# A change to a kernel

A Trainium2 kernel in raw Bass. Each change is traced through the code before it is run; then its result is given, and at the end why.

## The inputs

From the reference program:

~~~python
D_MODEL = 1024
BATCH = 1
SEQ = 512
DEPTH = 2
N_MIXERS = 2
N_NSA_LAYERS = (DEPTH + 1) // 2
N_HGRN_LAYERS = DEPTH // 2
NSA_HEADS = 16
NSA_KV_GROUPS = 4
NSA_GROUP_SIZE = NSA_HEADS // NSA_KV_GROUPS
NSA_HEAD_DIM = D_MODEL // NSA_HEADS
NSA_Q_DIM = NSA_HEADS * NSA_HEAD_DIM
NSA_KV_DIM = NSA_KV_GROUPS * NSA_HEAD_DIM
NSA_IN_DIM = NSA_Q_DIM + 6 * NSA_KV_DIM + 3 * NSA_HEADS
CMP_BLOCK = 32
CMP_STRIDE = 16
SEL_BLOCK = 64
N_SELECT = 8
WINDOW = 512
Q_BLOCK = 32
FORCED_SCORE = 1.0e4
REL_BUCKETS = 32
REL_MAX_DISTANCE = 1024
HGRN_EXPAND = 128
HGRN_HEADS = D_MODEL // HGRN_EXPAND
HGRN_KEY_DIM = HGRN_EXPAND
HGRN_VALUE_DIM = D_MODEL // HGRN_HEADS
HGRN_F_DIM = HGRN_HEADS * HGRN_KEY_DIM
HGRN_IN_DIM = 2 * HGRN_F_DIM + 2 * D_MODEL
HGRN_CHUNK = 32
MOE_GROUPS = 4
MOE_EXPERTS_PER_GROUP = 4
MOE_EXPERTS = MOE_GROUPS * MOE_EXPERTS_PER_GROUP
MOE_TOP_K = 2
MOE_FF = 512
MOE_ROW_BLOCK = 128
NORM_EPS = 1e-6
HEAD_DIM = 64
D_FF = 2752
A_HEADS = 6
A_WIDTH = 384
def setup_inputs(seed=0):
    out = dict(first_inputs(seed))
    for name, value in second_inputs(seed + 1).items():
        if name != "x":
            out[name + "_2"] = value
    return out
def setup_inputs(seed=0):
    import zlib
    import numpy as np
    out = dict(_drawn_inputs(seed))
    spreads = {}
    factors = {'norm_g': 3.33,
     'nsa_q_gain': 8.0,
     'nsa_k_gain': 8.0,
     'nsa_cmp_pe': 6.578,
     'hgrn_lower_bounds': 7.655,
     'hgrn_out_gain': 6.9,
     'ffn1_norm_2': 3.292,
     'rwkv_a0_2': 2.866,
     'rwkv_k_k_2': 8.0,
     'rwkv_k_a_2': 4.81,
     'rwkv_ln_w_2': 5.805,
     'rwkv_ln_b_2': 8.0,
     'rwkv_vres_mu_2': 44.427,
     'rwkv_v0_2': 67.989,
     'dsa_kv_norm_2': 8.0,
     'ffn2_norm_2': 4.671,
     'final_norm_2': 22.117}
    for name, (base, spread) in spreads.items():
        noise = np.random.default_rng([zlib.crc32(name.encode()), seed]).standard_normal(out[name].shape)
        drawn = base * np.exp(spread * noise) if base else spread * noise
        out[name] = jnp.asarray(drawn.astype(out[name].dtype))
    for name, factor in factors.items():
        out[name] = (out[name] * factor).astype(out[name].dtype)
    return out
~~~

## The kernel

This version passes the check below. Parts that the changes do not touch are left out, as marked.

~~~python
from contextlib import ExitStack
from itertools import chain
import numpy as np
import concourse.bass as bass
from concourse import mybir
ALU = mybir.AluOpType
ACT = mybir.ActivationFunctionType
F32 = mybir.dt.float32
F32R = mybir.dt.float32r
I32 = mybir.dt.int32
AX = mybir.AxisListType.X
NEG = -1.0e30
# ... lines 13 to 15 left out
SLOT = 4096
ARENA = 26240
# ... lines 18 to 23 stand in the diff
         ("vmu", 1), ("w0", 6), ("a0", 6), ("lora", 768), ("kk", 6), ("ka", 6), ("rk", 6), ("lnw", 6),
# ... lines 25 to 49 left out
    def mark(self, *key):
        self.n += self.step
        if key:
            self.table[key] = self.n
        return self.sem, self.step
    def also(self, *key):
        self.table[key] = self.n
    def at(self, *key):
        return self.sem, self.table[key] if self.final else 0
# ... lines 59 to 61 left out
    def wait_ge(self, sem, value):
        if value > self.known.get(id(sem), 0):
            self.known[id(sem)] = value
            self.e.wait_ge(sem, value)
    def chain(self):
        self.wait_ge(self.sem, self.n)
class Count:
    def op(self, *args, **kw):
        return self
    then_inc = wait_ge = dma_start = indirect_dma_start = matmul = transpose = activation = op
# ... lines 72 to 81 left out
    def take(self, key, *ends):
        i = self.n % len(self.bufs)
        self.n += 1
        self.place[key], self.before_it[key], self.ends[i] = i, self.ends[i], ends
        return self.bufs[i]
    def buf(self, key):
        return self.bufs[self.place.get(key, 0)]
    def before(self, key):
        return [signal.at(*event) for signal, *event in self.before_it[key]]
# ... lines 91 to 93 left out
def by_halves(x):
    return x.rearrange("p (a b) -> p b a", a=2)
def by_pairs(x):
    return x.rearrange("p (b a) -> p a b", a=2)
def in_halves(x):
    return x.rearrange("p (a b) -> p a b", a=2)
# ... lines 100 to 110 left out
def build(nc, T, out):
    ctx = ExitStack()
    with ctx:
# ... lines 114 to 117 left out
        def both(name, n):
            with nc.sbuf_tensor(name, [128, n], F32) as a:
                pass
            return a, sb(name + "_r", [128, n], F32R)
        slot_bufs = [sb(f"slot{i}", [128, SLOT])[:, :] for i in range(NSLOT)]
        xT = sb("xT", [128, 8, 512])
        hflat, hflat_r = both("hT", 4096)
        hT, hTr = (x[:, :].rearrange("p (k t) -> p k t", k=8) for x in (hflat, hflat_r))
# ... lines 126 to 129 left out
        modv = sb("modv", [128, 4, 24])
# ... lines 131 to 133 left out
        which = sb("which", [128, 32])[:, 0:6]
        arena, arena_r = both("arena", ARENA)
        psum = [ctx.enter_context(nc.psum_tensor(f"ps{i}", [128, 512], F32)) for i in range(8)]
# ... lines 137 to 143 stand in the diff
        consts_in, x_in, inputs_in = (Signal(sem(n), 16) for n in ("consts_in", "x_in", "inputs_in"))
# ... lines 145 to 149 left out
        rows_out = [Signal(sem(f"rows_out{i}"), 16) for i in range(2)]
        combined = [Signal(sem(f"combined{i}"), 16) for i in range(8)]
# ... lines 152 to 167 left out
            def take(self, key, *ends):
                return all_banks.take((self.stage, key), *ends)
            def buf(self, key):
                return all_banks.buf((self.stage, key))
            def before(self, key):
                return all_banks.before((self.stage, key))
# ... lines 174 to 183 left out
            def r(self, *shape):
                self.at += -self.at % 64
                return self.f(*shape, of=arena_r)
            def f(self, *shape, of=arena):
                n = int(np.prod(shape))
                assert self.at + n <= self.end, (self.at, n, self.end)
                ap = of[:, self.at:self.at + n]
                self.at += n
                if len(shape) == 2:
                    ap = ap.rearrange("p (a b) -> p a b", a=shape[0])
                if len(shape) == 3:
                    ap = ap.rearrange("p (a b c) -> p a b c", a=shape[0], b=shape[1])
                return ap
# ... lines 197 to 199 left out
        def cn(name):
            o, w = COFF[name]
            return const[:, o:o + w]
        ident, ones, blk = cn("ident"), cn("ones"), cn("blk")
# ... lines 204 to 262 left out
        def lin3_pe(p, c, ps, pieces, name, count, rh, rl, end, kt=8, ready=None, first=0, stacked=False):
# ... lines 264 to 305 left out
        def tok3_pe(p, c, ps, pieces, name, width, rh, rl, end, ready=None):
# ... lines 307 to 324 left out
        def busy_pe(p, bank, count):
            for _ in range(count):
                p.matmul(bank, ident, const[:, 0:bank.shape[-1]], start=True, stop=True, skip_group_check=True)
# ... lines 328 to 339 left out
        def rms_act(a, name, ps, m, dst, bias=None, split=False):
# ... lines 341 to 476 left out
        early, late = adas[0:4], adas[4:]
# ... lines 478 to 533 left out
        ar = Arena()
        Rb = ar.f(16, 512)
        pre.slices = [(arena[:, 4096 + i * SLOT:4096 + (i + 1) * SLOT], weights_in[NSLOT + i]) for i in range(4)]
        ar = Arena(20480)
        pre.sq, pre.rs, pre.tmp = [ar.f(512), ar.f(512)], ar.f(512), [ar.f(512), ar.f(512)]
# ... lines 539 to 541 left out
        pre.ps = Banks("pre")
# ... lines 543 to 637 left out
        ar = Arena()
        ar.at = 8192
        nsa.hl = Arena().r(8, 512)
        nsa.q = ar.f(8, 512)
        nsa.ks, nsa.kw = ar.f(2, 512), ar.f(2, 512)
# ... lines 643 to 648 left out
        mark = ar.at
# ... lines 650 to 654 left out
        nsa.ps = Banks("nsa")
# ... lines 656 to 851 left out
        ar.at = mark
        att = Stage("att")
        att.scores = ring([ar.f(2, 512) for _ in range(4)])
        att.turned = ring([ar.f(2, 512) for _ in range(3)])
# ... lines 856 to 858 left out
        att.ps = banks(0, 1, 2, 3, 4, 5)
        att.ada = banks(6)
        att.out = banks(7)
        att.lo = arena_r[:, 8192:12288].rearrange("p (k t) -> p k t", k=8)
# ... lines 863 to 981 left out
        def att_dve(v, cuts):
# ... lines 983 to 1022 left out
            def scale(u):
# ... lines 1024 to 1106 left out
        def res_dve(v, m, gate, moe):
            edge(dve, m.name)
            route_early_dve(v, moe)
            for i in range(8):
# ... lines 1111 to 1116 left out
                v.scalar_tensor_tensor(out=in_halves(xT[:, i, :]), in0=by_pairs(m.ps.buf((m.name, "out", i))),
                                       scalar=gate[:, i:i + 1],
                                       in1=in_halves(xT[:, i, :]), op0=ALU.mult, op1=ALU.add).then_inc(*dve.mark(m.name, "out", i))
        def moe_plan(l, resid):
# ... lines 1121 to 1127 left out
            m.first, m.second = banks(3), banks(4)
# ... lines 1129 to 1131 left out
            m.ext = [ar.f(SLOT) for _ in range(4)]
            m.rows = by4(m.ext[2])
            m.lg = ar.f(4, 20)
            m.root, m.rs, m.warm = ar.f(4), ar.f(4), ar.f(1)
# ... lines 1136 to 1142 stand in the diff
            m.row_end = lambda t4, hf: (act if t4 else dve).at(m.name, "row", t4, hf)
# ... lines 1144 to 1152 left out
            m.Lt = arena_r[:, ar.at:ar.at + 1024].rearrange("p (a b) -> p a b", a=8)
            assert ar.at + 1024 <= 5 * 4096
            m.xg = [ar.f(1024) for _ in range(2)]
            m.xh, m.xl = ([hflat_r[:, o:o + 1024] for o in (h, 2048 + h)] for h in (0, 1024))
            m.gsb = [ar.f(512) for _ in range(2)]
            m.spare = arena[:, ar.at:ar.at + 512]
# ... lines 1159 to 1164 stand in the diff
            m.steps = [[(t - 1, part, j) for part in range(2) for j in range(4) if 0 <= t - 1 < NB]
# ... lines 1166 to 1168 left out
            m.w = ring(list(zip(slot_bufs + m.ext[0:3], weights_in)))
            m.ps = Banks(m.name)
            m.yd = yrow[l]
            m.l = l
            return m
        def moe_sp(s, m):
# ... lines 1175 to 1200 left out
            for eng in (pe, act, dve):
                sp.wait_ge(*eng.at(n, "cuts used"))
# ... lines 1203 to 1260 left out
        def moe_pe(p, m):
# ... lines 1262 to 1303 left out
            pe.wait_ge(*dve.at(n, "first block"))
# ... lines 1305 to 1339 left out
            def up(b):
                xh, xl = m.xh[b % 2], m.xl[b % 2]
                for side, end in ((0, (act, n, "silu", b)), (1, (dve, n, "gated", b))):
# ... lines 1343 to 1345 left out
                    for j in range(4):
# ... lines 1347 to 1351 left out
                        for u in range(2):
                            k, cs = 2 * j + u, slice(u * 512, u * 512 + 512)
                            ks = slice(k * 128, k * 128 + 128)
                            p.matmul(bank, xh[:, ks], by_halves(hi[:, cs]), start=k == 0, stop=False, skip_group_check=True)
                            p.matmul(bank, xl[:, ks], by_halves(hi[:, cs]), start=False, stop=False, skip_group_check=True)
                            t = p.matmul(bank, xh[:, ks], by_halves(lo[:, cs]), start=False, stop=k == 7, skip_group_check=True)
# ... lines 1358 to 1364 stand in the diff
                pe.wait_ge(*dve.at(n, "a lo", b))
                for k in range(4):
# ... lines 1367 to 1370 left out
                    ks = slice(k * 128, k * 128 + 128)
                    for hf in range(2):
                        cs = slice(hf * 512, hf * 512 + 512)
                        p.matmul(bank[hf], ah[:, ks], by_halves(hi[:, cs]), start=k == 0, stop=False, skip_group_check=True)
                        p.matmul(bank[hf], al[:, ks], by_halves(hi[:, cs]), start=False, stop=False, skip_group_check=True)
# ... lines 1376 to 1385 stand in the diff
                    up(t - 1)
                if t == 1:
# ... lines 1388 to 1407 stand in the diff
            n = m.name
# ... lines 1409 to 1412 left out
        def route_tile_act(a, m, k):
            n = m.name
            act.wait_ge(*m.resid(k))
            a.activation(m.h[:, k, :], xT[:, k, :], ACT.Identity, scale=Acol[:, m.j, k:k + 1]).then_inc(*act.mark(n, "h", k))
            if k > 1:
                act.wait_ge(*pool.at(n, "sum", k - 2))
            a.activation(m.sq[k % 2], xT[:, k, :], ACT.Square).then_inc(*act.mark(n, "sq", k))
# ... lines 1420 to 1431 left out
        def moe_act(a, m, norm=None, cuts=None):
# ... lines 1433 to 1442 left out
            act.wait_ge(*pe.at(n, "cuts used"))
# ... lines 1444 to 1446 left out
            act.wait_ge(*dve.at(n, "second less first"))
            a.activation(m.w2, m.d, ACT.Exp).then_inc(*act.mark(n, "second exp"))
            act.wait_ge(*dve.at(n, "factor"))
            for t4 in range(1, 4):
                for hf in range(2):
                    act.wait_ge(*pe.at(n, "row", t4, hf))
                    a.activation(m.rows[:, t4, hf * 512:hf * 512 + 512], m.rps.buf((t4, hf)), ACT.Copy,
                                 scale=m.rs[:, t4:t4 + 1]).then_inc(*act.mark(n, "row", t4, hf))
            def turned(b, hf):
                return ps.buf(("x", b, hf)) if b else (m.first if hf else m.second).buf(("x", hf))
            def x_hi(b):
                if b > 1:
                    act.wait_ge(*pe.at(n, "used", b - 2, 1, 3))
# ... lines 1460 to 1468 left out
            def silu(b):
                if b > 1:
                    act.wait_ge(*pe.at(n, "a turned", b - 2))
                act.wait_ge(*pe.at(n, "used", b, 0, 3))
                a.activation(m.gsb[b % 2], ps.buf(("up", b, 0)), ACT.Silu).then_inc(*act.mark(n, "silu", b))
            def y(b):
                act.wait_ge(*pe.at(n, "y", b))
                if b > 1:
                    act.wait_ge(*rows_out[b % 2].at(n, b - 2))
                for hf in range(2):
                    a.activation(m.ysb[b % 2][:, hf * 512:hf * 512 + 512], ps.buf(("y", b, hf)), ACT.Copy) \
                        .then_inc(*act.mark(n, "y", b, hf))
# ... lines 1481 to 1486 stand in the diff
                for i in range(len(m.steps[t])):
# ... lines 1488 to 1498 stand in the diff
                    if i == 9 and t == NB:
# ... lines 1500 to 1516 stand in the diff
                for dt in range(8):
                    norm_act(a, norm, dt)
        def route_early_dve(v, m):
            n = m.name
            shift = modv[:, m.j, 0:8]
            v.tensor_tensor(m.shifts, m.router, shift.unsqueeze(2).to_broadcast([128, 8, 20]), ALU.mult).then_inc(*dve.mark())
            v.tensor_tensor(m.diag, ident.unsqueeze(1).to_broadcast([128, 8, 128]),
                            shift.unsqueeze(2).to_broadcast([128, 8, 128]), ALU.mult).then_inc(*dve.mark(n, "shift diagonal"))
        def moe_dve(v, m, norm=None, cuts=None):
# ... lines 1526 to 1529 left out
            def tt(o, x, y, op, *key):
                dve.chain()
                v.tensor_tensor(o, x, y, op).then_inc(*dve.mark(*key))
            def ts(o, x, s1, s2, op0, op1, *key):
# ... lines 1534 to 1538 left out
            def stt(o, x, s1, y, op0, op1, *key):
                dve.chain()
                v.scalar_tensor_tensor(out=o, in0=x, scalar=s1, in1=y, op0=op0, op1=op1).then_inc(*dve.mark(*key))
# ... lines 1542 to 1583 left out
            for hf in range(2):
                hs = slice(hf * 512, hf * 512 + 512)
                dve.wait_ge(*act.at(n, "shift row", hf))
                dve.wait_ge(*pe.at(n, "row", 0, hf))
                v.scalar_tensor_tensor(out=m.rows[:, 0, hs], in0=m.rps.buf((0, hf)), scalar=m.rs[:, 0:1],
                                       in1=m.shift_row[:, hs], op0=ALU.mult, op1=ALU.add).then_inc(*dve.mark(n, "row", 0, hf))
            bank = m.second.buf("ranks")
            dve.wait_ge(*pe.at(n, "ranks"))
            rank, iota = bank[:, 0:64].rearrange("p (a e) -> p a e", a=4), cn("iota")
# ... lines 1593 to 1599 left out
            v.tensor_tensor_scan(m.end, ones[:, 0:16], m.nb, 0.0, ALU.mult, ALU.add).then_inc(*dve.mark())
# ... lines 1601 to 1615 left out
            for jj in range(2):
                tt(m.Rt[:, 4 * jj:4 * jj + 4, :], m.Rt[:, 4 * jj:4 * jj + 4, :].bitcast(F32),
                   cn("tid").unsqueeze(2).to_broadcast([128, 4, NB + 1]), ALU.mult)
            tt(m.Lt, iota.unsqueeze(1).to_broadcast([128, 8, 128]), m.lo.unsqueeze(2).to_broadcast([128, 8, 128]), ALU.is_equal,
# ... lines 1620 to 1623 left out
            tt(m.cmpb, iota[:, 0:nx].unsqueeze(2).to_broadcast([128, nx, 16]), m.end.unsqueeze(1).to_broadcast([128, nx, 16]),
               ALU.is_ge)
            reduce(m.ebf, m.cmpb, ALU.add)
# ... lines 1627 to 1632 stand in the diff
                reduce(m.sg, m.ex, ALU.add)
                invert(m.sg)
                dve.wait_ge(*act.at(n, "second exp"))
                ts(m.d, m.w2, 1.0, None, ALU.add, None)
                invert(m.d)
                tt(m.w1, m.d, m.sg, ALU.mult)
                tt(m.w2, m.w2, m.w1, ALU.mult, n, "mix weights")
            def turned(b, hf):
                return ps.buf(("x", b, hf)) if b else (m.first if hf else m.second).buf(("x", hf))
            def x_lo(b):
                for hf in range(2):
                    hs = slice(hf * 512, hf * 512 + 512)
                    dve.wait_ge(*act.at(n, "x hi", b, hf))
                    v.tensor_tensor(m.xl[b % 2][:, hs], turned(b, hf), m.xh[b % 2][:, hs].bitcast(F32),
                                    ALU.subtract).then_inc(*dve.mark(n, "x lo", b, hf))
# ... lines 1648 to 1651 left out
            def gated(b):
                dve.wait_ge(*act.at(n, "silu", b))
                dve.wait_ge(*pe.at(n, "used", b, 1, 3))
                v.tensor_tensor(m.gsb[b % 2], m.gsb[b % 2], ps.buf(("up", b, 1)), ALU.mult) \
                    .then_inc(*dve.mark(n, "gated", b))
            for t in range(NB + 2):
# ... lines 1658 to 1661 left out
                for i in range(len(m.steps[t])):
# ... lines 1663 to 1671 left out
                    if i == 7 and t == 1:
# ... lines 1673 to 1705 stand in the diff
        def moe_pool(g, m):
# ... lines 1707 to 1709 left out
            for b in range(1, NB):
                if b > 2:
                    pool.wait_ge(*pe.at(n, "x turned", b - 2, 1))
# ... lines 1713 to 1727 stand in the diff
        ar = Arena()
# ... lines 1729 to 1732 left out
        ar = Arena(4 * 4096)
        hg.R0, hg.rows = ar.f(2, 8, 128), ar.f(2, 8, 128)
        hg.spans = Arena(5 * 4096).r(1024)
        ar = Arena(5 * 4096 + 1024)
        hg.places = ar.f(320)
        hg.after, hg.diag1 = hg.places[:, 0:128], hg.places[:, 288:320]
# ... lines 1739 to 1743 left out
        ar = Arena(ARENA - 4096)
        hg.hi, hg.kx = [ar.r(4, 128) for _ in range(2)], [ar.f(512) for _ in range(2)]
        hg.AT, hg.ke, hg.sq, hg.St = ar.f(512), ar.f(384), ar.f(512), [ar.f(128) for _ in range(3)]
        hg.X = [hflat[:, i * 2048:i * 2048 + 2048] for i in range(2)]
        hg.cuts = Cuts("hgrn", [rows_job(T["hgrn"][i], 512) for i in range(4)]
                       + [tiles_job(T["hgrn"][4 + i]) for i in range(4)])
        hg.ps = Banks("hgrn")
# ... lines 1751 to 1771 left out
        def hg_sums_pe(p, m):
# ... lines 1773 to 1784 stand in the diff
            pe.wait_ge(*act.at("hgrn", "x rows"))
            for t4 in range(4):
# ... lines 1787 to 1808 stand in the diff
            v.tensor_tensor(hg.lb, sm("hl0"), sm("hl1"), ALU.max).then_inc(*dve.mark())
            dve.chain()
            v.tensor_tensor(hg.t1, sm("hl0"), hg.lb, ALU.subtract).then_inc(*dve.mark())
            v.tensor_tensor(hg.t2, sm("hl1"), hg.lb, ALU.subtract).then_inc(*dve.mark("hgrn", "bound less top"))
# ... lines 1813 to 1820 left out
            v.tensor_tensor(hg.oml, hg.t1, hg.oml, ALU.mult).then_inc(*dve.mark("hgrn", "bounds"))
        def hg_proj_pe(p):
# ... lines 1823 to 1829 left out
            p.matmul(bank, ones, m.gsb[0], start=True, stop=True, skip_group_check=True).then_inc(*pe.mark("hgrn", "factor"))
# ... lines 1831 to 1836 left out
            for b in range(2):
                for hf in range(2):
# ... lines 1839 to 1842 left out
                    for h in range(4):
                        t = p.matmul(bank[:, h * 128:h * 128 + 128], hg.R0[:, b, 4 * hf + h, :], ident, start=True, stop=True,
# ... lines 1845 to 1850 left out
            lin3_pe(p, hg.cuts, hg.ps, pieces, ("hgrn", "proj"), 16, hTr, hg.hl, lambda i: (act, "hgrn", "proj", i))
# ... lines 1852 to 1858 stand in the diff
                .then_inc(*act.mark("hgrn", "root"))
            for k in range(8):
                act.wait_ge(*dve.at("hgrn", "whole", k))
                a.activation(hTr[:, k, :], hg_tmp(k), ACT.Identity,
                             bias=modv[:, 2, k:k + 1]).then_inc(*act.mark("hgrn", "x hi", k))
# ... lines 1864 to 1867 left out
            for s_ in range(4):
                hs = slice(4 * (s_ % 2), 4 * (s_ % 2) + 4)
# ... lines 1870 to 1880 left out
                for t4 in range(4):
                    if s_ < 2:
                        bank = by4(hg.ps.buf(("hgrn", "f", s_, t4)))
                        act.wait_ge(*pe.at("hgrn", "f", s_))
                        a.activation(chunk_of(hg.L, hs, t4), bank, ACT.Sigmoid).then_inc(*act.mark())
# ... lines 1886 to 1898 left out
                if s_ > 1:
                    act.wait_ge(*dve.at("hgrn", "f", s_ - 2))
                    a.activation(hg.L[:, hs, :], hg.L[:, hs, :], ACT.Ln).then_inc(*act.mark("hgrn", "log", s_ - 2))
# ... lines 1902 to 1910 left out
        def hg_proj_dve(v):
# ... lines 1912 to 1916 left out
            v.tensor_tensor(by4(m.gsb[0]), ident.unsqueeze(1).to_broadcast([128, 4, 128]),
                            hg.rs.unsqueeze(2).to_broadcast([128, 4, 128]), ALU.mult).then_inc(*dve.mark("hgrn", "factor diagonal"))
# ... lines 1919 to 1933 left out
            for s_ in range(4):
                hs = slice(4 * (s_ % 2), 4 * (s_ % 2) + 4)
                for i in range((1, 3, 0, 0)[s_], 8):
                    cut_lo(v, c, 8 * s_ + i + 3)
                if s_ < 2:
                    for t4 in range(4):
# ... lines 1940 to 1944 left out
                        v.tensor_tensor(x, x, hg.rows[:, 1, hs, :], ALU.mult).then_inc(*dve.mark())
                        v.tensor_tensor(k, k, hg.rows[:, 1, hs, :], ALU.mult).then_inc(*dve.mark())
                        dve.chain()
                        v.tensor_tensor(x, x, hg.rows[:, 0, hs, :], ALU.add).then_inc(*dve.mark("hgrn", "f", s_))
# ... lines 1949 to 1953 left out
                        v.tensor_copy(hg.v[:, hs, t4, :], by4(hg.ps.buf(("hgrn", "v", s_ - 2, t4)))) \
# ... lines 1955 to 1959 left out
        def hg_scan_pe(p):
# ... lines 1961 to 2089 left out
            for s, (t, half) in enumerate(hg.parts):
# ... lines 2091 to 2107 left out
                for k in range(4 * half, 4 * half + 4):
                    ks = slice(k % 4 * 128, k % 4 * 128 + 128)
# ... lines 2110 to 2123 left out
        def hg_scan_act(a):
# ... lines 2125 to 2170 left out
            def roots(g):
                hs = slice(16 * g, 16 * g + 16)
# ... lines 2173 to 2183 left out
            def y_hi(h):
                act.wait_ge(*dve.at("hgrn", "y", h))
                a.activation(hg.Lr[:, h, :], hg.q[:, h, :], ACT.Copy).then_inc(*act.mark("hgrn", "y hi", h))
# ... lines 2187 to 2235 left out
        def hg_scan_dve(v):
# ... lines 2237 to 2276 left out
                v.tensor_copy(hg.St[0], bank[:, 0:128]).then_inc(*dve.mark("hgrn", "S", h, 0))
# ... lines 2278 to 2285 left out
                v.tensor_copy(hg.ss[:, 4 * h:4 * h + 4], hg.misc.buf(("sums", h))[:, 0:4]).then_inc(*dve.mark("hgrn", "sums", h))
            def factors(g):
                hs = slice(16 * g, 16 * g + 16)
                dve.wait_ge(*act.at("hgrn", "roots", g))
                v.reciprocal(hg.ss[:, hs], hg.ss[:, hs]).then_inc(*dve.mark("hgrn", "factors", g))
            def y(h):
                dve.wait_ge(*pool.at("hgrn", "gated", h))
                dve.wait_ge(*pe.at("hgrn", "spread", h))
                v.scalar_tensor_tensor(out=hg.q[:, h, :], in0=hg.q[:, h, :], scalar=sm("out_gain"),
                                       in1=hg.misc.buf(("spread", h)), op0=ALU.mult, op1=ALU.mult) \
                    .then_inc(*dve.mark("hgrn", "y", h))
            def y_lo(h):
                dve.wait_ge(*act.at("hgrn", "y hi", h))
                v.tensor_tensor(hg.ktr[:, h, :], hg.q[:, h, :], hg.Lr[:, h, :].bitcast(F32), ALU.subtract) \
                    .then_inc(*dve.mark("hgrn", "y lo", h))
# ... lines 2301 to 2359 left out
                g.tensor_tensor(k, k, hg.ke, ALU.mult).then_inc(*pool.mark("hgrn", "ke", h))
# ... lines 2361 to 2368 left out
                g.tensor_tensor(hg.q[:, h, :], hg.q[:, h, :], hg.g[:, h, :], ALU.mult).then_inc(*pool.mark("hgrn", "gated", h))
# ... lines 2370 to 2515 left out
        def mix_plan(l):
# ... lines 2517 to 2560 left out
            early, late = slot_bufs[1], slot_bufs[0]
# ... lines 2562 to 2640 left out
        def mix_proj_pe(p, m):
# ... lines 2642 to 2646 left out
            for s, i in enumerate(m.order):
# ... lines 2648 to 2667 left out
                elif s == 11:
# ... lines 2669 to 2672 left out
                    for t4 in range(4):
                        ts = slice(t4 * 128, t4 * 128 + 128)
# ... lines 2675 to 2681 left out
        def mix_proj_act(a, m):
            n, c = m.name, m.cuts
            side = index_act(a, m)
            for s in range(len(m.order) + 2):
                first, second = mix_cuts(m, s)
                for i in first:
                    cut_hi(a, c, i)
                if 0 < s <= len(m.order):
                    i = m.order[s - 1]
                    if i is None:
                        for t4 in range(4):
                            act.wait_ge(*pe.at(n, "tok"))
                            a.activation(m.rv[:, t4, :], m.ps.buf((n, "tok", t4))[:, 0:256], ACT.Identity,
                                         scale=rs_col[:, t4:t4 + 1]).then_inc(*act.mark(n, "tok", t4))
# ... lines 2696 to 2735 left out
        def mix_proj_dve(v, m):
# ... lines 2737 to 2767 left out
            for s in range(len(m.order) + 3):
                first, second = mix_cuts(m, s)
# ... lines 2770 to 2942 left out
        def index_act(a, m):
            n = m.name
            u = 0
            for qt in range(1, 4):
                w = (qt + 1) * 128
                for h in range(8):
# ... lines 2949 to 2953 left out
                    a.activation(m.rel[u % 2][:, 0:w], m.ps.buf(("index", qt, h))[:, 0:w], ACT.Relu,
                                 scale=0.125 * 8 ** -0.5).then_inc(*act.mark(n, "relu", qt, h))
# ... lines 2956 to 3123 left out
            def take(key, *end):
                bank = ps.take(key, *end)
                for e in ps.before(key):
                    pe.wait_ge(*e)
                return bank
# ... lines 3129 to 3234 left out
            def tt(o, x, y, op, *key):
                dve.chain()
                v.tensor_tensor(o, x, y, op).then_inc(*dve.mark(*key))
# ... lines 3238 to 3307 left out
            def take(what, end):
                bank = [m.cps.take((what, i, r), end(r)) for r in range(2)]
                for r in range(2):
                    for e in m.cps.before((what, i, r)):
                        pe.wait_ge(*e)
                return bank
# ... lines 3314 to 3436 left out
            def take(key, *end):
                bank = ps.take(key, *end)
                for e in ps.before(key):
                    pe.wait_ge(*e)
                return bank
# ... lines 3442 to 3533 left out
        PARTS = [(j, ks, t) for j in range(2) for ks in ((4, 5, 6, 7), (3, 0, 1, 2)) for t in range(4)]
# ... lines 3535 to 3703 left out
        fin.ps = Banks("fin")
# ... lines 3705 to 3935 left out
    m1 = _rows(a["moe_w1"]).reshape(32, 1, 128, 4096)
    m3 = _rows(a["moe_w3"]).reshape(32, 1, 128, 4096)
    m2 = _rows(a["moe_w2"]).reshape(32, 1, 128, 4096)
# ... lines 3939 to 4009 left out
~~~

## The check

Each version is built for the chip and then run in the instruction-level simulator with its race detector on. The run must end, and the outputs must be finite and agree with the reference within bounds. A version can fail by a data race, a semaphore race, a deadlock, NaN or inf, wrong values, a read of memory that it has not written, or a refusal by the build. The simulator fills memory that was never written with NaN and refuses most reads of bytes that still belong to an earlier tile. The race detector takes semaphore waits and drains, with what follows from them, as order. Queue order serves between TensorE's matmuls and transposes, except in the row-tile case below; on another engine it does not order a compute instruction's write after an earlier compute instruction's read, whatever the distance. It also counts as data races, when nothing orders them, two engines on one PSUM bank and 32-partition quadrant, reads included; two matmuls from different row tiles of one tiling mode into one bank and quadrant; and two Pool instructions in which different Q7 cores both read or both write the same 16 partitions, the cores being counted from each operand's start partition. A wait on an engine's compute instruction covers its earlier compute instructions. Most reads of SBUF or PSUM bytes last written under another tensor's name are refused, padding included.

## Change 1, to the kernel above

~~~diff
--- before.py
+++ after.py
@@ -18,6 +18,8 @@
 AEND = ARENA - 2048
 NB = 23
 NE = 16
+TAIL = 2
+NG = NB - TAIL
 SMALL = [("c", 8), ("ada_b", 96), ("norm_g", 32), ("q_gain", 1), ("k_gain", 3), ("pe_k", 32), ("pe_v", 32),
          ("w2k", 128), ("w2v", 128), ("hl0", 8), ("hl1", 8), ("out_gain", 1),
          ("router", 2 * 160), ("f1n", 16), ("mixn", 16), ("f2n", 16), ("finn", 8), ("mu", 20),
@@ -137,7 +139,7 @@
         rdram = nc.dram_tensor("rdram", (16, 640), F32).ap()
         skew = nc.dram_tensor("skew", (16, 128 * 641), F32).ap()
         hrow = nc.dram_tensor("hrow", (512, 1024), F32).ap()
-        yrow = [nc.dram_tensor(f"yrow{i}", (NB * 128, 1024), F32).ap() for i in range(2)]
+        yrow = [nc.dram_tensor(f"yrow{i}", (NG * 128, 1024), F32).ap() for i in range(2)]
         pe, act, dve, pool = (Engine(sem(f"{n}_done")) for n in ("pe", "act", "dve", "pool"))
         sp = Engine(sem("sp_none"))
         weights_in = [Signal(sem(f"weights_in{i}"), 16) for i in range(NSLOT + 5)]
@@ -1136,7 +1138,10 @@
             m.mx, m.ex, m.sg, m.oh = ar.f(4), ar.f(4, 4), ar.f(4), ar.f(4, 4)
             m.el, m.eq, m.count, m.fresh = ar.f(4, 4), ar.f(4, 4), ar.f(16), ar.f(16)
             m.o1, m.o2, m.prod = ar.f(4, 4), ar.f(4, 4), ar.f(4, 16)
-            m.m1, m.m2, m.w1, m.w2, m.d = ar.f(4), ar.f(4), ar.f(4), ar.f(4), ar.f(4)
+            m.m1, m.m2, m.w12, m.d = ar.f(4), ar.f(4), ar.f(8), ar.f(4)
+            m.w1, m.w2, m.kept = m.w12[:, 0:4], m.w12[:, 4:8], ar.f(8)
+            m.late, m.lo1, m.late_lo, m.late_w = ar.f(TAIL, 8), ar.f(8), ar.f(TAIL, 8), ar.f(TAIL, 8)
+            m.spot_lo, m.spot_w, m.share = ar.f(TAIL, 4), ar.f(TAIL, 4), ar.f(TAIL)
             m.H, m.pk = ar.f(2, 64), ar.f(2, 64)
             m.in_blocks, m.in_first = ar.f(8), ar.f(4)
             m.M16, m.nb, m.end, m.jump = ar.f(64), ar.f(16), ar.f(16), ar.f(16)
@@ -1159,6 +1164,13 @@
             assert ar.at + 512 <= 5 * 4096 + 1024
             m.ah, m.al = [ar.r(512) for _ in range(2)], [ar.r(512) for _ in range(2)]
             m.ysb = [ar.f(1024) for _ in range(2)]
+            m.spot_r = [ar.r(512) for _ in range(TAIL)]
+            m.spot = m.xg[(NB - 2) % 2].rearrange("p (a b) -> p a b", a=4 * TAIL)
+            m.picked = [m.ext[2][:, i * 1024:i * 1024 + 1024] for i in range(4)] + m.xg \
+                + [hflat[:, o:o + 1024] for o in (2048, 3072)]
+            m.sums = [m.ext[0][:, i * 1024:i * 1024 + 1024] for i in range(4)]
+            m.yh, m.yl = ([arena_r[:, o + i * 1024:o + i * 1024 + 1024] for i in range(TAIL)]
+                          for o in (SLOT, SLOT + 2048))
             cut_r = [arena_r[:, 3 * SLOT:3 * SLOT + 2048], arena_r[:, 3 * SLOT + 2048:4 * SLOT],
                      wbuf_r[:, 0:2048], wbuf_r[:, 2048:4096]]
             m.pairs = ring([(x[:, 0:1024], x[:, 1024:2048]) for x in cut_r])
@@ -1358,7 +1370,7 @@
                         t.then_inc(*pe.mark(n, "used", b, side, j))
             def down(b):
                 ah, al = m.ah[b % 2], m.al[b % 2]
-                bank = [ps.take(("y", b, hf), (act, n, "y", b, hf)) for hf in range(2)]
+                bank = [ps.take(("y", b, hf), (act, n, "y", b, hf) if b < NG else (dve, n, "y lo", b)) for hf in range(2)]
                 for hf in range(2):
                     for e in ps.before(("y", b, hf)):
                         pe.wait_ge(*e)
@@ -1376,10 +1388,34 @@
                         t = p.matmul(bank[hf], ah[:, ks], by_halves(lo[:, cs]), start=False, stop=k == 3, skip_group_check=True)
                     t.then_inc(*pe.mark(n, "used", b, 2, k))
                 pe.also(n, "y", b)
+            def turn_spots():
+                bank = [ps.take(("spot", i), (act, n, "spot", i)) for i in range(TAIL)] + [ps.take("share", (act, n, "share"))]
+                pe.wait_ge(*pool.at(n, "spots"))
+                for i in range(TAIL):
+                    for e in ps.before(("spot", i)):
+                        pe.wait_ge(*e)
+                    for t4 in range(4):
+                        t = p.transpose(bank[i][:, t4 * 128:t4 * 128 + 128], m.spot[:, 4 * i + t4, :], ident)
+                    t.then_inc(*pe.mark(n, "spot turned", i))
+                for e in ps.before("share"):
+                    pe.wait_ge(*e)
+                for i in range(TAIL):
+                    for t4 in range(4):
+                        t = p.matmul(bank[TAIL][:, i:i + 1], m.spot[:, 4 * i + t4, :], m.spot_w[:, i, t4:t4 + 1],
+                                     start=i == 0 and t4 == 0, stop=t4 == 3, skip_group_check=True)
+                t.then_inc(*pe.mark(n, "share"))
+            def put(bank, i, dt, first):
+                ks = slice(dt * 128, dt * 128 + 128)
+                pe.wait_ge(*dve.at(n, "y lo", NG + i))
+                p.matmul(bank, m.yh[i][:, ks], by_halves(m.spot_r[i]), start=first, stop=False, skip_group_check=True)
+                return p.matmul(bank, m.yl[i][:, ks], by_halves(m.spot_r[i]), start=False, stop=i == TAIL - 1,
+                                skip_group_check=True)
             index()
             for t in range(NB + 2):
                 if 1 < t < NB:
                     turn_x(t)
+                if t == NB:
+                    turn_spots()
                 if 1 <= t - 2 < NB - 1:
                     turn_a(t - 2)
                 if 0 <= t - 1 < NB:
@@ -1388,20 +1424,21 @@
                     turn_x(1)
                 if 0 <= t - 2:
                     down(t - 2)
-            out = [[ps.take(("out", hf, i), (dve, n, "out" if hf else "half", 2 * i + 1)) for i in range(4)] for hf in range(2)]
-            for hf in range(2):
-                for i in range(4):
-                    for e in ps.before(("out", hf, i)):
+            out = [ps.take(("out", dt), (dve, n, "out", dt)) for dt in range(8)]
+            for dt in range(6):
+                for e in ps.before(("out", dt)):
+                    pe.wait_ge(*e)
+                put(out[dt], 0, dt, True)
+            for dt in range(8):
+                if dt > 5:
+                    for e in ps.before(("out", dt)):
                         pe.wait_ge(*e)
-            busy_pe(p, out[0][0], 12)
-            for t4 in range(4):
-                pe.wait_ge(*dve.at(n, "mixed", t4))
-                for dt in range(8):
-                    o = dt % 2 * 256 + t4 % 2 * 128
-                    p.transpose(out[t4 // 2][dt // 2][:, o:o + 128], m.ext[t4][:, dt * 128:dt * 128 + 128], ident) \
-                        .then_inc(*pe.mark(n, "turned", t4, dt))
-                if t4 < 3:
-                    busy_pe(p, out[1][3][:, 384:512], 4)
+                    put(out[dt], 0, dt, True)
+                for t4 in range(4):
+                    pe.wait_ge(*dve.at(n, "mixed", t4))
+                    p.matmul(out[dt][:, t4 * 128:t4 * 128 + 128], m.sums[t4][:, dt * 128:dt * 128 + 128], ident, start=False,
+                             stop=False, is_transpose=True, skip_group_check=True)
+                put(out[dt], 1, dt, False).then_inc(*pe.mark(n, "turned", dt))
             if m.l == 0:
                 hg_sums_pe(p, m)
         def route_early_act(a, m):
@@ -1481,6 +1518,25 @@
             def y_out(b):
                 act.wait_ge(*act.at(n, "y", b, 1))
                 a.dma_start(m.yd[b * 128:b * 128 + 128, :], m.ysb[b % 2]).then_inc(*rows_out[b % 2].mark(n, b))
+            def spots():
+                for i in range(TAIL):
+                    act.wait_ge(*pe.at(n, "spot turned", i))
+                    a.activation(in_halves(m.spot_r[i]), by_pairs(ps.buf(("spot", i))), ACT.Copy) \
+                        .then_inc(*act.mark(n, "spot", i))
+                act.wait_ge(*pe.at(n, "share"))
+                a.activation(m.share, ps.buf("share")[:, 0:TAIL], ACT.Copy).then_inc(*act.mark(n, "share"))
+            def y_hi(b):
+                act.wait_ge(*pe.at(n, "y", b))
+                act.wait_ge(*dve.at(n, "lo", NB - 1, 2, 3))
+                act.wait_ge(*act.at(n, "share"))
+                for hf in range(2):
+                    a.activation(m.yh[b - NG][:, hf * 512:hf * 512 + 512], ps.buf(("y", b, hf)), ACT.Copy,
+                                 scale=m.share[:, b - NG:b - NG + 1]).then_inc(*act.mark(n, "y hi", b, hf))
+            def weighted(t4):
+                y0 = m.picked[2 * t4]
+                act.wait_ge(*pool.at(n, "kept"))
+                act.wait_ge(*combined[2 * t4].at(n))
+                a.activation(y0, y0, ACT.Copy, scale=m.kept[:, t4:t4 + 1]).then_inc(*act.mark(n, "weighted", t4))
             for t in range(NB + 2):
                 if t == 0:
                     x_hi(0)
@@ -1488,11 +1544,13 @@
                     piece = next(ahead, None)
                     if piece is not None:
                         moe_hi(a, m, piece)
-                    if i == 0 and t > 2:
+                    if i == 0 and 2 < t < NG + 3:
                         y(t - 3)
                     if i == (6 if t == 1 else 1) and t < NB:
                         x_hi(t)
-                    if i == 2 and t > 2:
+                    if i == 1 and t == NB:
+                        spots()
+                    if i == (1 if t == NG + 2 else 2) and 2 < t < NG + 3:
                         y_out(t - 3)
                     if i == 2 and 1 < t <= NB:
                         a_hi(t - 2)
@@ -1500,17 +1558,14 @@
                         a_hi(t - 1)
                     if i == 4 and 0 < t <= NB:
                         silu(t - 1)
-            y(NB - 1)
-            y_out(NB - 1)
+            y_hi(NG)
+            for t4 in range(4):
+                weighted(t4)
+            y_hi(NB - 1)
             for i in range(4 if m.l else 3):
                 cut_hi(a, cuts, i)
             if m.l == 0:
                 hg_bounds_act(a)
-            act.wait_ge(*dve.at(n, "mix weights"))
-            for t4 in range(4):
-                y0 = m.ext[t4][:, 0:1024]
-                act.wait_ge(*combined[2 * t4].at(n))
-                a.activation(y0, y0, ACT.Copy, scale=m.w1[:, t4:t4 + 1]).then_inc(*act.mark(n, "weighted", t4))
             if m.l == 0:
                 hg_squares_act(a, m)
             if norm is not None:
@@ -1627,6 +1682,7 @@
             ts(m.ebf, m.ebf, NE - 1.0, None, ALU.min, None)
             copy(m.ebi, m.ebf, n, "experts")
             def mix_weights():
+                stt(m.in_blocks, m.hi, NG - 0.5, m.in_blocks, ALU.is_lt, ALU.mult)
                 ts(m.in_blocks, m.in_blocks, 128.0, None, ALU.mult, None)
                 copy(m.slot_i, m.in_blocks)
                 dve.wait_ge(*act.at(n, "group exp"))
@@ -1673,33 +1729,37 @@
                         gated(0)
                     if i == 8 and t <= NB:
                         gated(t - 1)
-            mix_weights()
+                    if i == 10 and t == 2:
+                        mix_weights()
+            def y_lo(b):
+                for hf in range(2):
+                    hs = slice(hf * 512, hf * 512 + 512)
+                    dve.wait_ge(*act.at(n, "y hi", b, hf))
+                    v.scalar_tensor_tensor(out=m.yl[b - NG][:, hs], in0=ps.buf(("y", b, hf)), scalar=m.share[:, b - NG:b - NG + 1],
+                                           in1=m.yh[b - NG][:, hs].bitcast(F32), op0=ALU.mult, op1=ALU.subtract) \
+                        .then_inc(*dve.mark(n, "y lo", b))
+            def mixed(t4):
+                y0, y1 = m.picked[2 * t4:2 * t4 + 2]
+                dve.wait_ge(*act.at(n, "weighted", t4))
+                dve.wait_ge(*combined[2 * t4 + 1].at(n))
+                v.scalar_tensor_tensor(out=m.sums[t4], in0=y1, scalar=m.kept[:, 4 + t4:5 + t4], in1=y0, op0=ALU.mult, op1=ALU.add) \
+                    .then_inc(*dve.mark(n, "mixed", t4))
+            def onto(dt):
+                dve.wait_ge(*pe.at(n, "turned", dt))
+                v.scalar_tensor_tensor(out=xT[:, dt, :], in0=ps.buf(("out", dt)), scalar=modv[:, m.j, 16 + dt:17 + dt],
+                                       in1=xT[:, dt, :], op0=ALU.mult, op1=ALU.add).then_inc(*dve.mark(n, "out", dt))
+            y_lo(NG)
+            for t4 in range(4):
+                mixed(t4)
+            y_lo(NB - 1)
             for i in range(4 if m.l else 3):
                 cut_lo(v, cuts, i)
             if m.l == 0:
                 hg_bounds_dve(v)
-            def mixed(t4):
-                y0, y1 = m.ext[t4][:, 0:1024], m.ext[t4][:, 1024:2048]
-                dve.wait_ge(*act.at(n, "weighted", t4))
-                dve.wait_ge(*combined[2 * t4 + 1].at(n))
-                v.scalar_tensor_tensor(out=y0, in0=y1, scalar=m.w2[:, t4:t4 + 1], in1=y0, op0=ALU.mult, op1=ALU.add) \
-                    .then_inc(*dve.mark(n, "mixed", t4))
-            def onto(hf, dt):
-                ts = slice(256 * hf, 256 * hf + 256)
-                dve.wait_ge(*pe.at(n, "turned", 2 * hf + 1, dt | 1))
-                v.scalar_tensor_tensor(out=xT[:, dt, ts], in0=ps.buf(("out", hf, dt // 2))[:, dt % 2 * 256:dt % 2 * 256 + 256],
-                                       scalar=modv[:, m.j, 16 + dt:17 + dt], in1=xT[:, dt, ts], op0=ALU.mult, op1=ALU.add) \
-                    .then_inc(*dve.mark(n, "out" if hf else "half", dt))
-            mixed(0)
-            mixed(1)
             for dt in range(8):
-                onto(0, dt)
-            mixed(2)
-            mixed(3)
-            for dt in range(8):
+                onto(dt)
                 if norm is not None and dt > 1:
                     norm_dve(v, norm, dt - 2)
-                onto(1, dt)
             if norm is not None:
                 norm_dve(v, norm, 6)
                 norm_dve(v, norm, 7)
@@ -1713,15 +1773,43 @@
                 g.indirect_dma_start(m.xg[b % 2], None, hrow,
                                      bass.IndirectOffsetOnAxis(ap=m.idx[:, b:b + 1], axis=0)) \
                     .then_inc(*gathered[b % 2].mark(n, b))
-            pool.wait_ge(*dve.at(n, "mix weights"))
-            pool.wait_ge(*pe.at(n, "y", NB - 1))
+            spots_pool(g, m)
             for i in range(2):
-                pool.wait_ge(*rows_out[i].at(n, NB - 1 - (NB - 1 - i) % 2))
+                pool.wait_ge(*rows_out[i].at(n, NG - 1 - (NG - 1 - i) % 2))
+            pool.wait_ge(*pe.at(n, "x turned", NB - 1, 1))
+            pool.wait_ge(*pe.at(n, "share"))
+            pool.wait_ge(*pe.at(n, "used", NG, 1, 3))
+            pool.wait_ge(*dve.at(n, "lo", NG - 1, 2, 3))
             for i in range(8):
                 jj, t4 = i % 2, i // 2
-                g.indirect_dma_start(m.ext[t4][:, jj * 1024:jj * 1024 + 1024], None, m.yd,
+                g.indirect_dma_start(m.picked[i], None, m.yd,
                                      bass.IndirectOffsetOnAxis(ap=m.sl_i[jj][:, t4:t4 + 1], axis=0)) \
                     .then_inc(*combined[i].mark(n))
+        def spots_pool(g, m):
+            n, iota = m.name, cn("iota")
+            def both(x):
+                return x.unsqueeze(1).to_broadcast([128, TAIL, 8])
+            def tt(o, x, y, op, *key):
+                pool.chain()
+                g.tensor_tensor(o, x, y, op).then_inc(*pool.mark(*key))
+            pool.wait_ge(*dve.at(n, "mix weights"))
+            for i in range(TAIL):
+                g.tensor_scalar(m.late[:, i, :], m.hi, float(NG + i), None, ALU.is_equal).then_inc(*pool.mark())
+            g.tensor_scalar(m.lo1, m.lo, 1.0, None, ALU.add).then_inc(*pool.mark())
+            g.tensor_scalar(m.kept, m.hi, NG - 0.5, None, ALU.is_lt).then_inc(*pool.mark())
+            tt(m.late_lo, m.late, both(m.lo1), ALU.mult)
+            tt(m.late_w, m.late, both(m.w12), ALU.mult)
+            tt(m.kept, m.kept, m.w12, ALU.mult, n, "kept")
+            tt(m.spot_lo, m.late_lo[:, :, 0:4], m.late_lo[:, :, 4:8], ALU.add)
+            tt(m.spot_w, m.late_w[:, :, 0:4], m.late_w[:, :, 4:8], ALU.add)
+            pool.chain()
+            g.tensor_scalar(m.spot_lo, m.spot_lo, 1.0, None, ALU.subtract).then_inc(*pool.mark())
+            pool.wait_ge(*pe.at(n, "x turned", NB - 2, 1))
+            pool.chain()
+            for i in range(TAIL):
+                for t4 in range(4):
+                    g.tensor_scalar(m.spot[:, 4 * i + t4, :], iota, m.spot_lo[:, i, t4:t4 + 1], None, ALU.is_equal) \
+                        .then_inc(*pool.mark(n, "spots"))
         hg = Stage("hgrn")
         hg.hl = Arena(ARENA - 4096).r(8, 512)
         hg.root, hg.rs = tiny[:, 44:48], tiny[:, 48:52]
@@ -1773,12 +1861,11 @@
             bank = hg.ps.take("rows", (act, "hgrn", "x rows"))
             for e in hg.ps.before("rows"):
                 pe.wait_ge(*e)
-            for hf, ts in enumerate((slice(0, 256), slice(256, 512))):
-                for k in range(8):
-                    c = k % 4 * 32
-                    pe.wait_ge(*act.at("hgrn", "x sq", k, hf))
-                    p.matmul(bank[c:c + 32, ts], ones[:, 0:32], hg_sq(m, k, hf), start=k < 4, stop=k > 3,
-                             skip_group_check=True).then_inc(*pe.mark("hgrn", "x sums", k, hf))
+            for k in range(8):
+                c = k % 4 * 32
+                pe.wait_ge(*act.at("hgrn", "x sq", k))
+                p.matmul(bank[c:c + 32, :], ones[:, 0:32], hg_sq(m, k), start=k < 4, stop=k > 3,
+                         skip_group_check=True).then_inc(*pe.mark("hgrn", "x sums", k))
             bank = hg.ps.take("sums", (act, "hgrn", "root"))
             for e in hg.ps.before("sums"):
                 pe.wait_ge(*e)
@@ -1787,22 +1874,20 @@
                 t = p.matmul(bank[:, t4:t4 + 1], m.gsb[1][:, t4 * 128:t4 * 128 + 128], corners, start=True, stop=True,
                              skip_group_check=True)
             t.then_inc(*pe.mark("hgrn", "x col"))
-        def hg_sq(m, k, hf):
-            o = k % 2 * 512 + hf * 256
-            return m.xg[k // 2 % 2][:, o:o + 256]
+        def hg_sq(m, k):
+            o = k % 2 * 512
+            return m.xg[k // 2 % 2][:, o:o + 512]
         def hg_bounds_act(a):
             act.wait_ge(*dve.at("hgrn", "bound less top"))
             a.activation(hg.t1, hg.t1, ACT.Exp).then_inc(*act.mark())
             a.activation(hg.t2, hg.t2, ACT.Exp).then_inc(*act.mark("hgrn", "bound exp"))
             a.activation(hg.root, eps[:, 0:1].to_broadcast([128, 4]), ACT.Sqrt).then_inc(*act.mark())
         def hg_squares_act(a, m):
-            for hf, done in enumerate(("half", "out")):
-                for k in range(8):
-                    if k > 3:
-                        act.wait_ge(*pe.at("hgrn", "x sums", k - 4, hf))
-                    act.wait_ge(*dve.at(m.name, done, k))
-                    a.activation(hg_sq(m, k, hf), xT[:, k, hf * 256:hf * 256 + 256], ACT.Square) \
-                        .then_inc(*act.mark("hgrn", "x sq", k, hf))
+            for k in range(8):
+                if k > 3:
+                    act.wait_ge(*pe.at("hgrn", "x sums", k - 4))
+                act.wait_ge(*dve.at(m.name, "out", k))
+                a.activation(hg_sq(m, k), xT[:, k, :], ACT.Square).then_inc(*act.mark("hgrn", "x sq", k))
         def hg_tmp(k):
             return moes[0].spare if k % 2 else moes[0].gsb[1]
         def hg_bounds_dve(v):
@@ -1852,7 +1937,7 @@
             edge(pe, "hgrn scan")
         def hg_proj_act(a):
             c, m = hg.cuts, moes[0]
-            act.wait_ge(*pe.at("hgrn", "x sums", 7, 1))
+            act.wait_ge(*pe.at("hgrn", "x sums", 7))
             a.activation(m.gsb[1], hg.ps.buf("rows"), ACT.Copy).then_inc(*act.mark("hgrn", "x rows"))
             act.wait_ge(*pe.at("hgrn", "x col"))
             a.activation(hg.root, hg.ps.buf("sums")[:, 0:4], ACT.Sqrt, scale=1.0 / 1024, bias=eps) \
~~~

### Trace

1. The hunks in order.
- Constants: `TAIL = 2`, `NG = 21`; `NB` stays 23.
- `yrow` shrinks to 21·128 rows.
- `moe_plan`: `w12`, `kept`, `late`, `lo1`, `late_lo`, `late_w`, `spot_lo`, `spot_w`, `share`.
- `moe_plan`: `spot_r` (2×512), `spot` on `xg[1]`, `picked` on `ext[2]`, `xg`, `hflat[2048:4096]`; `sums` on `ext[0]`; `yh`/`yl` in `arena_r` from SLOT.
- PE: new end of the "y" banks, `turn_spots` (3 banks), `put`, and 8 "out" banks that sum late blocks and transposes.
- ACT: `spots`, `y_hi`, `weighted`; `y`/`y_out` only for b<21.
- DVE: `mix_weights` moves to t=2, i=10; `y_lo`, `mixed` and `onto` are new or changed.
- Pool: `spots_pool`, new waits, gathers into `picked`.
- hgrn: squares and sums over whole 512 columns, keys without `hf`.

2. Space. New small tiles: 8+16+8+16+16+8+8+2 = 82 words; `w12` replaces `w1`,`w2`. The assert `ar.at + 512 <= 5 * 4096 + 1024` then needs the start A of `xg` at or below 17920. A cannot be formed, since lines 1144-1152 are left out. If it holds, `ah`/`al` begin at or below 20992, end by 23040, `ysb` by 25088, `spot_r` by 26112, under ARENA = 26240. `hg.hl` shows an arena reaching ARENA. The 82 words against the assert stay an open build risk.

3. Routing arithmetic. `in_blocks` is multiplied by (hi < 20.5), so a late pick gathers row 0. `yrow` rows 0..2687 are all written by b=0..20, so row 0 is real data, and `kept` is 0 for it. `late_lo` holds lo+1 or 0; the two picks are added and 1 subtracted, giving lo or -1. Could both picks of one token land in one block? Each block serves one expert and the picks are distinct experts, so no. Index order: `Rt[:, 4 * jj:4 * jj + 4` is choice-major, and so is `w12` (w1 then w2). This matches.

4. `mix_weights` at t=2, i=10: `steps[2]` has 8+4 = 12 entries, so it runs. Its ACT waits ("group exp", "second exp") are issued before ACT's main loop. No wait points back at t≥2. The definitions of `m.hi` and `m.lo` are left out; printed code reads `m.lo` as a [128,8] float.

5. Pool chain. The first four `tensor_scalar` are independent; each `tt` begins with `pool.chain()`, and the subtraction and the spot writes have their own. All operands start at partition 0, so each core stays on its 16 partitions. All lie in SBUF. `spot` overwrites `xg[1]`, which held block 21; `pe.at(n, "x turned", NB - 2, 1)` covers PE's read. Gather 22 goes to `xg[0]`, so the spot writes do not meet it.

6. Spot maths. The transpose gives [slot, token]. ACT writes token 2b+a to a·256+b (`in_halves`, `by_pairs`); `by_halves` reads it back in token order. `share` starts only once: column 1's first matmul finds its bit clear and overwrites, as the Trainium skill's PSUM page states. Multiplying y by share and adding through the 0/1 `spot_r` gives the late contribution. Padding slots have share 0.

7. Banks, ring of eight. At t=22 the takes are x22 (2), a20, up21 (2), y20 (2). At t=23: spot0 follows y19's second half, read by ACT at t=22; spot1 and share follow x22's two banks. Then a21, up22 (2), y21 (2). The place of block 22's a-turn is left out. If it sits inside `up`, y22 follows spot1 and share, whose ends ACT posts at t=23. Does the output then wait on itself? Six out banks precede y22's two; two of them follow y21, ended by "y lo" 21, and `put(...,0)` needs that same event. Out 6 and 7 wait for "y lo" 22, taken only when dt > 5, so PE does not hold up anything those events need.

8. Cycle check. ACT at t=23 does y(20), then `spots`, then y_out(20). `spots` needs PE, PE needs Pool "spots", and Pool waits there only on mix weights and x turned 21. The rows_out waits come after `spots_pool`. DVE y_lo(22) needs y_hi(22), which follows `weighted`, which needs the gathers; the gathers need used(21,1,3), lo(20,2,3), x turned 22 and share. None needs the outputs. It closes.

9. Reuse by `picked`. `hflat[2048:4096]` is `xh[1]` and `xl[1]`, odd blocks; block 21 is the last, covered by used(NG,1,3), and DVE's read of `xh[1]` precedes that. `xg[0]` is covered by x turned 22, `xg[1]` by share. `ext[2]`: slot_bufs 0 and 1 are named, and five ring slots would fit. With 69 takes ending (20,2),(22,0),(22,1),(21,2),(22,2), index 64 falls on slot 4 = `ext[2]`, matching lo(20,2,3); index 67 on `ext[0]`, 68 on `ext[1]`. NSLOT is left out, but the waits agree with this reading.

10. `yh`,`yl` over `ext[1]`: `y_hi` waits lo(22,2,3), covering DVE's reads and, through the hi-before-lo order, ACT's own. DVE writes `yl` after "y hi". Queue order alone would not serve for `sums` over `ext[0]`: DVE read it as weights. `mixed` waits for "weighted", which follows `y_hi(NG)` on ACT, which waited on lo(22,2,3). Ordered. Names: `yh`/`yl` are written and read through `arena_r`, `sums` through `arena`, `picked` through `arena` or `hflat`.

11. DVE reads `share` and `kept`: share reaches it through "y hi" (ACT waits its own "share"), kept through "weighted". In `y_lo`, ACT may read half 1 while DVE reads half 0: different banks. The per-half wait orders the same bank. One PSUM input, so legal.

12. The transposes: `start=False ... is_transpose=True`, fp32 into a bank already filled by `put`. Do they overwrite? The PSUM page says transposes of 1- or 2-byte elements never accumulate; for fp32 it says the bit is set on the outputs and lists no such exception. The first `put` set all 512 columns' bits, so an fp32 pass with flag 0 would add. That 4-byte transposes add is implied rather than stated outright, so this carries residual risk. Input and output dtypes are both F32.

13. hgrn tail. `hg_sq` writes `xg` after DVE "out" k; that follows all `mixed`, the last readers of `picked[4]` and `picked[5]`. k>3 waits "x sums" k-4. The four 32-partition strips start once each. `hg_proj_act` waits "x sums", 7. The removed "half" events have no printed user left.

14. Removed waits: ACT's "mix weights" is replaced by Pool "kept", which follows it. Pool's "y" 22 guarded `ext` reuse that no longer exists. For layer 1, norm buffers are left out; PE now reads `ext[0]`, `ext[1]` and `spot_r` while the early norms run, and an overlap cannot be tested.

15. Weighing: no printed line gives a race, cycle or stale read. The riskiest new accesses are the accumulating fp32 transpose, then `sums` over weight slots, closed by `act.wait_ge(*dve.at(n, "lo", NB - 1, 2, 3))`. The forecast is a pass, with wrong values or a build assert as the leftovers.

Verdict before the run: it passes the check (chance of passing: 77 in 100).

### Result

The version passed the check. It also gave the right result on a Trainium2 chip.

## Why change 1 passed

A near version failed with a data race:

~~~text
RaceCondition: Single-core race (core 0)
WRITE(hT) without proper synchronization with prior op READ(hT_r) which is PE instruction #3953, but this WRITE is only synchronized with PE instructions through #3933. The current op is SDMA packets on SWDGE queue 0 (qPoolDynamic) engines 0,1,2,3,4,5,6,7,8,9,10,11,12,13,14,15 (#28 on engine 0).
Prior Instruction I-5977 :  PE Matmult out=[dt.float32@ps3_set:[[512, 128], [1, 512]]] in=[dt.float32r@arena_r_set+12288:[[26240, 128], [1, 256], [256, 2]], dt.float32r@hT_r_set+1024:[[4096, 128], [1, 128]]] start_tensor_calc=False stop_tensor_calc=False tile_size=(128, 128) tile_position=(0, 0) 
[cut]
~~~

From that version to this one:

~~~diff
--- before.py
+++ after.py
@@ -1168,5 +1168,5 @@
             m.spot = m.xg[(NB - 2) % 2].rearrange("p (a b) -> p a b", a=4 * TAIL)
             m.picked = [m.ext[2][:, i * 1024:i * 1024 + 1024] for i in range(4)] + m.xg \
-                + [hflat[:, o:o + 1024] for o in (1024, 3072)]
+                + [hflat[:, o:o + 1024] for o in (2048, 3072)]
             m.sums = [m.ext[0][:, i * 1024:i * 1024 + 1024] for i in range(4)]
             m.yh, m.yl = ([arena_r[:, o + i * 1024:o + i * 1024 + 1024] for i in range(TAIL)]
~~~

The easiest place to break was `m.picked`: the Pool gathers write into bytes that the last expert blocks still use. `m.xh, m.xl` are built from `(h, 2048 + h)` for `h in (0, 1024)`, so even blocks hold `xh` at 0 and `xl` at 1024, and odd blocks hold them at 2048 and 3072. Block 22 is even and block 21 odd. The last two gathers go to `(2048, 3072)`, both odd-block buffers, last read by block 21. The code's wait `pool.wait_ge(*pe.at(n, "used", NG, 1, 3))`, with `NG` 21, covers them.

The near version had `(1024, 3072)`. Offset 1024 is `xl[0]`, which block 22 still reads and no PE wait before the gathers reaches: the latest, `"share"`, is marked in `turn_spots()`, which runs before block 22's `up`. The message names a PE matmul reading `hT_r_set+1024`, #3953, with the write ordered only through #3933, and a write to `hT` from `qPoolDynamic`; block 20's reads come before the awaited `"used"` of block 21, so the reader is block 22. `hT` and `hT_r` share their bytes through `both`.

The deciding rule is the check's, shown by the message: a DMA's write over bytes that an engine reads needs semaphore waits or drains, with what follows from them, that cover the earlier read. The remaining gathers have their own waits: `"share"` for `xg[1]`, `"x turned"` of block 22 for `xg[0]`, `"lo"` of block 20 for `ext[2]`.

The trace in hindsight. The forecast was right. Step 9 decided it: "`hflat[2048:4096]` is `xh[1]` and `xl[1]`, odd blocks", tied to the wait on block 21; the near version's failure confirms that map.

Step 14 is false in "guarded `ext` reuse that no longer exists": `picked[0]` to `picked[3]` still gather into `ext[2]`, now guarded by `"lo", NG - 1, 2, 3`.

The pass settles the doubt in step 2 about the assert, in step 12 about the adding fp32 transpose (the chip run was right too), and in step 14 about layer 1's norms in this check. Steps 4, 7 and 9 rested on left-out lines for the step list, the place of block 22's turn and `NSLOT`.

To carry over. When a gather reuses a double buffer while the last blocks still run, work out by parity which block owns each offset, under both tensor names, and check that the wait names the last reader of that offset.
